# A change to a kernel

A Trainium2 kernel in raw Bass. Each change is traced through the code before it is run; then its result is given, and at the end why.

## The inputs

From the reference program:

~~~python
D_MODEL = 1024
BATCH = 1
SEQ = 256
DEPTH = 1
HEAD_DIM = 64
ROPE_DIM = HEAD_DIM // 4
ROPE_THETA = 500000.0
DIFF_HEADS = 4
DIFF_V_DIM = 2 * HEAD_DIM
NSA_HEADS = 8
NSA_KV_HEADS = 2
NSA_GROUP = NSA_HEADS // NSA_KV_HEADS
N_BRANCH = 3
CMP_BLOCK = 32
CMP_STRIDE = 16
CMP_HIDDEN = 4 * HEAD_DIM
SEL_BLOCK = 64
SEL_TOP_N = 16
WINDOW = 512
D_FF = 2816
Q_BLOCK = 128
SEL_Q_CHUNK = 64
MIX_WIDTH = DIFF_HEADS * DIFF_V_DIM + NSA_HEADS * HEAD_DIM
IN_SIZES = (DIFF_HEADS * 2 * HEAD_DIM, DIFF_HEADS * 2 * HEAD_DIM, DIFF_HEADS * DIFF_V_DIM,
            NSA_HEADS * HEAD_DIM) + (NSA_KV_HEADS * HEAD_DIM,) * 6 + (NSA_HEADS * N_BRANCH,)
IN_WIDTH = sum(IN_SIZES)
EPS = 1e-6
NEG_INF = -1e30
FORCE_SCORE = 1e9
DEPTH_2 = 2
ATTN_HEADS = 16
ATTN_KV_HEADS = 4
ATTN_GROUP = ATTN_HEADS // ATTN_KV_HEADS
ATTN_HEAD_DIM = 64
ATTN_Q_DIM = ATTN_HEADS * ATTN_HEAD_DIM
ATTN_KV_DIM = ATTN_KV_HEADS * ATTN_HEAD_DIM
ATTN_IN_DIM = ATTN_Q_DIM + 2 * ATTN_KV_DIM
WINDOW_2 = 128
def setup_inputs(seed=0):
    out = dict(first_inputs(seed))
    for name, value in second_inputs(seed + 1).items():
        if name != "x":
            out[name + "_2"] = value
    return out
def setup_inputs(seed=0):
    import zlib
    import numpy as np
    out = dict(_drawn_inputs(seed))
    spreads = {}
    factors = {'lambda_k1': 8.0,
     'lambda_q2': 8.0,
     'cmp_pe_k': 8.0,
     'attn_q_gain_2': 7.648,
     'attn_k_gain_2': 8.0,
     'gdn_norm_2': 3.486,
     'ffn_conv_b_2': 5.572,
     'attn_sinks_2': 8.0}
    for name, (base, spread) in spreads.items():
        noise = np.random.default_rng([zlib.crc32(name.encode()), seed]).standard_normal(out[name].shape)
        drawn = base * np.exp(spread * noise) if base else spread * noise
        out[name] = jnp.asarray(drawn.astype(out[name].dtype))
    for name, factor in factors.items():
        out[name] = (out[name] * factor).astype(out[name].dtype)
    return out
~~~

## The kernel

This version passes the check below. Parts that the changes do not touch are left out, as marked.

~~~python
from contextlib import ExitStack
import numpy as _np
import concourse.bass as bass
from concourse import mybir
SEQ, D = 256, 1024
ITEM = 2048
EPS = 1e-6
NEG = -1e30
MIX_Q_ORDER = [0, 4, 1, 5, 2, 6, 3, 7]
ATT_Q_ORDER = [8 * p + 4 * a + j for p in range(2) for j in range(4) for a in range(2)]
ATT_HEADS = [4 * g + h for g in range(4) for h in (0, 2, 1, 3)]
LEVELS = [32, 64]
# ... lines 13 to 17 left out
COUNTS = [("ff1", 33), ("mix_in", 15), ("mix_out", 4), ("ff2", 33), ("att_in", 6), ("att_out", 4),
          ("glu1", 36), ("gdn_qkv", 16), ("gdn_z", 8), ("gdn_out", 8), ("glu2", 36)]
FIRST, N_ITEMS = {}, 0
for _name, _n in COUNTS:
# ... lines 22 to 29 stand in the diff
MIX_ORDER = [9, 0, 1, 2, 3, 11, 12, 13, 14, 4, 5, 6, 7, 8, 10]
TURN_AT = [3, 4, 5, 6, 10, 11, 12]
def two_blocks(nc, ins, out):
# ... lines 33 to 35 left out
    with ctx:
        def sb(name, shape, dt=f32):
            return ctx.enter_context(nc.sbuf_tensor(name, shape, dt))
        def sem(name):
            return ctx.enter_context(nc.semaphore(name))
# ... lines 41 to 45 left out
        aT_hi = sb("aT_hi", [128, 8, SEQ], f32r)
        aT_lo = sb("aT_lo", [128, 8, SEQ], f32r)
# ... lines 48 to 52 left out
        xn = sb("xn", [128, 2, D])
        post_gain = sb("post_gain", [128, D])
        par = sb("par", [128, sum(PARAMS.values())])
        con = sb("con", [128, sum(CONSTS.values())])
# ... lines 57 to 63 stand in the diff
                if n == name:
                    return buffer[:, at:at + width]
                at += width
# ... lines 67 to 76 left out
        ident = C("ident")
        gains = P("gains").rearrange("p (n k) -> p n k", k=8)
        bank = [ctx.enter_context(nc.psum_tensor(f"bank{i}", [128, 512], f32)) for i in range(8)]
# ... lines 80 to 98 left out
        proj = room(2, 2816)
# ... lines 100 to 142 left out
        small_T = xn[0:32, 1, 768:1024]
        at = [0]
        def small(*shape):
            n = 1
# ... lines 147 to 153 stand in the diff
        sumsq = small(4)
        rstd = small(2)
        lam = small(8)
        gates = small(2, 24)
# ... lines 158 to 169 left out
        beta = small(2, 16)
        head_rstd = small(40)
        qk_rstd = head_rstd[:, 0:32]
        decay = small(2, 16)
# ... lines 174 to 179 stand in the diff
        rate = small(16)
        masks = sb("masks", [128, 3, 512], bf16)
        ident_b = sb("ident_b", [128, 128], bf16)
        pos_i = sb("pos_i", [128, 2], mybir.dt.int32)
# ... lines 184 to 186 left out
        post_gain_loaded, stored = sem("post_gain_loaded"), sem("stored")
        w_hi_done, w_lo_done, item_done = sem("w_hi_done"), sem("w_lo_done"), sem("item_done")
        dve_step, act_step, pool_step = sem("dve_step"), sem("act_step"), sem("pool_step")
        x_ready = sem("x_ready")
        squares_ready, variance_ready, rstd_ready = sem("squares_ready"), sem("variance_ready"), sem("rstd_ready")
        rows_ready, turned, turned_hi, turned_lo = sem("rows_ready"), sem("turned"), sem("turned_hi"), sem("turned_lo")
# ... lines 193 to 198 stand in the diff
        keys_zeroed, v_padded = sem("keys_zeroed"), sem("v_padded")
# ... lines 200 to 202 left out
        gates_ready, gates_tanh = sem("gates_ready"), sem("gates_tanh")
# ... lines 204 to 253 left out
        def projections(p):
            return sum(b < 11 for b in MIX_ORDER[:p])
# ... lines 256 to 267 left out
        def turned_bank(name, j):
            if name == "gdn_out0":
                return bank[(0, 1, 4, 5)[j]]
            return bank[4 + j] if name in NORMS or name == "gdn_out1" else bank[j]
        def heads_squared(t):
# ... lines 273 to 278 stand in the diff
            def pair(m, q):
# ... lines 280 to 294 left out
        def _(sp):
# ... lines 296 to 300 left out
            for s in range(3):
                sp.dma_start(raw[:, s, :], ins["weights"][s]).then_inc(slot_loaded[s], 16)
            sp.wait_ge(con_loaded, 16)
            sp.dma_start(con[:, 128:], ins["consts"][:, 128:]).then_inc(con_loaded, 16)
            with sp.Fori(1, N_ITEMS // 3) as r:
                for s in range(3):
                    sp.wait_ge(w_lo_done, 3 * r + s - 2)
                    item = ins["weights"][bass.ds(3 * r + s, 1), :, :]
                    sp.dma_start(raw[:, s, :], item.rearrange("a p n -> p (a n)")).then_inc(slot_loaded[s], 16)
            for i in range(N_ITEMS // 3 * 3, N_ITEMS):
                sp.wait_ge(w_lo_done, i - 2)
                sp.dma_start(raw[:, i % 3, :], ins["weights"][i]).then_inc(slot_loaded[i % 3], 16)
            for t in range(2):
                sp.wait_ge(x_ready, 2 * len(NORMS) + t - 1)
# ... lines 315 to 317 left out
        def _(pe):
            def exact(to, w, left, start, stop, moving_w=False):
                w_parts, l_parts = w, left
                pairs = [(w_parts[0], l_parts[0]), (w_parts[0], l_parts[1]), (w_parts[1], l_parts[0])]
                for n, (a, b) in enumerate(pairs):
                    lhsT, rhs = (b, a) if moving_w else (a, b)
                    last = nc.tensor.matmul(to, lhsT, rhs, start=start and n == 0, stop=stop and n == 2)
                return last
            def weights(i, a, b):
                return w_hi[:, i % 3, a:b], w_lo[:, i % 3, a:b]
            def left(k, a=0, b=SEQ):
                if k >= 8:
                    return hT_hi[:, k - 8, a:b], hT_lo[:, k - 8, a:b]
                return aT_hi[:, k, a:b], aT_lo[:, k, a:b]
            def keep_clock(to, n):
                for _ in range(n):
                    nc.tensor.matmul(to[:, :], ident, con[:, 0:512], start=True, stop=True)
            def turn_rows(name, source):
                def turn(t, k):
                    to = turned_bank(name, k // 2)[:, 256 * (k % 2) + 128 * t:256 * (k % 2) + 128 * t + 128]
# ... lines 338 to 352 stand in the diff
                    pe.wait_ge(o_normed, j // 2 + 1)
                else:
                    pe.wait_ge(o_last, 1)
                if j in (4, 5):
                    pe.wait_ge(turned_lo, turn("gdn_out0") + j - 1)
# ... lines 358 to 361 left out
                for k in range(2):
                    for t in range(2):
                        rows = slice(2048 + 128 * (2 * j + k), 2176 + 128 * (2 * j + k))
# ... lines 365 to 367 left out
            def ffn(name):
                n_tiles, conv, f0 = FFNS[name]
                turn_rows(name, xn)
                def tile(f, i, q):
                    pe.wait_ge(w_lo_done, i + 1 + 6 * q)
# ... lines 373 to 375 left out
                    for part in range(2):
                        for k in range(8):
                            at = 1024 * part + 128 * k
                            if f == 0 and part == 0 and k % 2 == 0:
                                pe.wait_ge(turned_lo, turn(name) + k // 2 + 1)
# ... lines 381 to 403 stand in the diff
                                 kk == 0, kk == 7)
# ... lines 405 to 411 left out
            def project_out(name, halves=1):
                parts = 2 * halves
                for h in range(2):
                    for q in range(parts):
                        i = FIRST[name] + parts * h + q
                        pe.wait_ge(w_lo_done, i + 1)
                        for t in range(2):
                            for n in range(4):
                                kk = 4 * q + n
                                if h == 0 and halves == 1 and t == 0 and kk % 2 == 0:
                                    pe.wait_ge(turned_lo, turn(name) + kk // 2 + 1)
                                if h == 0 and halves == 1 and t == 1 and kk == 0:
                                    pe.wait_ge(turned_lo, turn(name) + 3)
                                if h == 0 and halves == 2 and n == 0 and t == 0:
                                    pe.wait_ge(turned_lo, turn("gdn_out0") + 2 * q + 2)
# ... lines 427 to 432 left out
                            if t == 0 and h == 1 and q == parts - 1:
                                last.then_inc(y_done, 1)
                        last.then_inc(item_done, 1)
# ... lines 436 to 438 left out
            def turn_heads(layer, b, to):
# ... lines 440 to 443 left out
                for j in range(2):
                    for t in range(2):
                        at = 128 * (2 * b + j)
# ... lines 447 to 463 stand in the diff
                    t, h0, count = groups[n]
# ... lines 465 to 517 left out
                for n in range(len(groups)):
# ... lines 519 to 526 left out
                    if layer == "mix_in" and n == 14:
                        for t in range(2):
                            pe.wait_ge(diff_normed, t + 1)
                        for j in range(2):
                            for k in (2 * j, 2 * j + 1):
                                for t in range(2):
                                    at = 256 * (k % 2) + 128 * t
                                    last = nc.tensor.transpose(bank[j][:, at:at + 128],
                                                               xn[:, t, 128 * k:128 * k + 128], ident)
# ... lines 536 to 544 stand in the diff
                        pe.wait_ge(w_lo_done, i + 1)
# ... lines 546 to 551 left out
                        last.then_inc(item_done, 1)
                    if p == 1:
                        project_small(0, 24)
                        pe.wait_ge(c_twice, 1)
                        for kv in range(2):
                            for g in range(2):
                                for t in range(2):
                                    at = 512 * t + 256 * kv + 128 * g
# ... lines 560 to 565 left out
                    if p == 3:
                        pe.wait_ge(gates_tanh, 1)
# ... lines 568 to 605 left out
                pe.wait_ge(copied, 11)
            def compressed_products():
# ... lines 608 to 612 left out
                for g in range(2):
                    for h in range(2):
                        last = nc.tensor.matmul(bank[1][0:15, 64 * g:64 * g + 64],
                                                hidden2[:, 2 + h, 15 * g:15 * g + 15], w2v[:, h, :],
# ... lines 617 to 624 stand in the diff
                    turn_heads("att_in", b, [3, 7])
                pe.wait_ge(heads_copied, 12)
                pe.wait_ge(copied, 17)
            z_chunks = [0]
            def z_part(n):
                for c in range(z_chunks[0], z_chunks[0] + n):
                    i, t, kk = c // 16, c % 16 // 8, c % 8
                    if c % 16 == 0:
                        pe.wait_ge(w_lo_done, FIRST["gdn_z"] + i + 1)
# ... lines 634 to 640 left out
                    if c % 16 == 15:
                        last.then_inc(item_done, 1)
# ... lines 643 to 872 left out
            def delta_last():
# ... lines 874 to 883 left out
                new_second(3)
# ... lines 885 to 897 stand in the diff
            ffn("glu1")
            turn_rows("gdn_qkv", xn)
# ... lines 900 to 912 left out
        def _(act):
            done = [0]
            def link(instruction):
                done[0] += 1
                instruction.then_inc(act_step, 1)
                act.wait_ge(act_step, done[0])
            def split(i, r=0):
                if i >= N_ITEMS:
                    return
                act.wait_ge(slot_loaded[i % 3], 16 * (i // 3 + 1) + 16 * r)
                if i >= 3:
                    act.wait_ge(item_done, i - 2 + 3 * r)
                nc.scalar.activation(w_hi[:, i % 3, :], raw[:, i % 3, :], ACT.Copy).then_inc(w_hi_done, 1)
# ... lines 926 to 942 left out
            def norm_squares(name):
                n = NORMS.index(name)
                for t in range(2):
                    if n == 0:
                        act.wait_ge(x_loaded[t], 16)
                    else:
                        act.wait_ge(x_ready, 2 * n + t - 1)
                    nc.scalar.activation(xn[:, t, :], x[:, t, :], ACT.Square, accum_out=sumsq[:, t:t + 1])\
                        .then_inc(squares_ready, 1)
            def pre_norm(name):
                norm_squares(name)
                n = NORMS.index(name)
                if n == 0:
                    split(0)
                turn_out(name, lambda k: gains[:, n, k:k + 1])
                if n == 0:
                    split(1)
                split(FIRST[name] + 2)
                if n == 0:
                    set_up()
            def ffn(name):
                n_tiles, conv, f0 = FFNS[name]
                pre_norm(name)
                def tile(f, i, q):
                    gate = bank[4 + f % 4][:, 0:256]
                    act.wait_ge(item_done, i + 1 + 6 * q)
                    tanh_of = gate
                    if conv:
# ... lines 971 to 973 left out
                        nc.scalar.activation(f_gate[:, f % 2, :], gate, ACT.Identity,
                                             scale=at_tile(tap, f, q, 2), bias=at_tile(bias, f, q))\
                            .then_inc(gate_scaled, 1)
# ... lines 977 to 987 stand in the diff
                if tap is None:
                    return table[:, bass.ds(f + 4 * q, 1)]
                return table[:, bass.ds(f + 4 * q, 1), tap:tap + 1].rearrange("p a b -> p (a b)")
            def results_done(name, t):
                if t == 0:
# ... lines 993 to 1008 stand in the diff
                source = bank[banks[b % len(banks)]][:, :].rearrange("p (j c) -> p j c", j=2)
                if layer == "mix_in" and b in (2, 3):
# ... lines 1011 to 1013 left out
                else:
                    at = 2 * b if b < 2 or layer == "att_in" else 2 * b - 4
# ... lines 1016 to 1020 left out
                nc.scalar.activation(to[1][64:128], source[64:128], ACT.Copy, scale=scales[b])\
                    .then_inc(heads_copied, 1)
            def mixer_projection():
# ... lines 1024 to 1030 stand in the diff
                            act.wait_ge(c_turned, kv + 1)
                            rows = bank[kv][:, :].rearrange("p (g c) -> p g c", g=2)
                            nc.scalar.activation(blockT[0:64, kv, :, :], rows[0:64, :, :], ACT.Copy)
                            nc.scalar.activation(blockT[64:128, kv, :, 0:255], rows[64:128, :, 1:256], ACT.Copy)\
# ... lines 1035 to 1042 stand in the diff
                        act.wait_ge(c_gelu_arg, 1)
                        nc.scalar.activation(hidden2[:, :, 0:30], hidden2[:, :, 0:30], ACT.Tanh,
                                             scale=0.7978845608028654).then_inc(c_tanh, 1)
                    if p == 12:
                        for t in range(2):
                            act.wait_ge(c_masked, t + 1)
                            nc.scalar.activation(cmp_s[:, t], cmp_s[:, t], ACT.Exp).then_inc(c_expo, 1)
# ... lines 1050 to 1056 stand in the diff
                            act.wait_ge(head_sums, p - 1)
                        nc.scalar.activation(squares_of(p), proj[:, :, 256 * p:256 * p + 256], ACT.Square)\
# ... lines 1059 to 1067 left out
            def diff_squared(t):
                act.wait_ge(pv_done, (1, 7)[t])
                nc.scalar.activation(heads_squared(t), bank[t][:, :], ACT.Square).then_inc(diff_squares, 1)
# ... lines 1071 to 1227 left out
            def set_up():
# ... lines 1229 to 1234 left out
                nc.scalar.activation(trig[:, 1, :], trig[:, 0, :], ACT.Sin)
# ... lines 1236 to 1251 stand in the diff
            splits(FIRST["att_out"], 3)
            ffn("glu1")
            pre_norm("gdn_qkv")
# ... lines 1255 to 1274 left out
        def _(pool):
            steps = [0]
            def link(instruction):
                steps[0] += 1
                instruction.then_inc(pool_step, 1)
                pool.wait_ge(pool_step, steps[0])
            def pad_values(heads_before, blocks_before, first):
                pool.wait_ge(heads_ready, heads_before)
                link(nc.gpsimd.memset(v_pad, 0.0))
                pool.wait_ge(copied, blocks_before)
# ... lines 1285 to 1289 left out
            def power(n, value, result):
                pool.wait_ge(variance_ready, n + 1)
                nc.gpsimd.tensor_tensor(result, value, half[:, 0:1].broadcast_to(result.shape), ALU.pow)\
                    .then_inc(rstd_ready, 1)
            def load_post_gain(n):
                if n:
                    pool.wait_ge(x_ready, 2 * n)
                pool.dma_start(post_gain[:, :], ins["post_gains"][n:n + 1, :].broadcast_to((128, D)))\
                    .then_inc(post_gain_loaded, 16)
            link(nc.gpsimd.memset(half, -0.5))
            load_post_gain(0)
            powers = [0]
# ... lines 1302 to 1310 stand in the diff
                for p in range(5):
# ... lines 1312 to 1332 left out
            pool.wait_ge(rstd_ready, 2)
            link(nc.gpsimd.memset(z_silu[64:128, 2:4, :], 0.0))
            link(nc.gpsimd.memset(z_silu[0:64, 6:8, :], 0.0))
            link(nc.gpsimd.memset(heads[64:128, 8:11:2, :], 0.0))
# ... lines 1337 to 1343 stand in the diff
                power_of(r16[:, t, 0:4], r16[:, t, 0:4])
            post_norm()
# ... lines 1346 to 1352 stand in the diff
            pre_norm()
# ... lines 1354 to 1363 left out
            nc.gpsimd.tensor_copy(masks[:, 1, :].rearrange("p (h c) -> p h c", h=4), spread(C("after"), 4, 1))
# ... lines 1365 to 1396 left out
        def _(dve):
            chain = [0]
            def link(instruction):
                chain[0] += 1
                instruction.then_inc(dve_step, 1)
                dve.wait_ge(dve_step, chain[0])
            def split(i, r=0):
                if i >= N_ITEMS:
                    return
                dve.wait_ge(w_hi_done, i + 1 + 3 * r)
                nc.vector.tensor_tensor(w_lo[:, i % 3, :], raw[:, i % 3, :], w_hi[:, i % 3, :].bitcast(f32),
                                        ALU.subtract).then_inc(w_lo_done, 1)
            powers = [0]
            def power_of(instruction):
                powers[0] += 1
                instruction.then_inc(variance_ready, 1)
                dve.wait_ge(rstd_ready, powers[0])
            def turn_out(name, scale, banks=range(4)):
                n = TURNS.index(name)
                hi, lo = (hT_hi, hT_lo) if name == "gdn_out1" else (aT_hi, aT_lo)
                for j in banks:
# ... lines 1418 to 1426 left out
                    last.then_inc(turned_lo, 1)
            def pre_norm(name):
                n = NORMS.index(name)
                for t in range(2):
                    dve.wait_ge(squares_ready, 2 * n + t + 1)
                    power_of(nc.vector.tensor_scalar(rstd[:, t:t + 1], sumsq[:, t:t + 1], 1.0 / D, EPS,
                                                     ALU.mult, ALU.add))
                    nc.vector.tensor_scalar(xn[:, t, :], x[:, t, :], rstd[:, t:t + 1], None, ALU.mult)\
                        .then_inc(rows_ready, 1)
                if n == 0:
                    split(0)
                if name in ("ff2", "glu1", "glu2"):
                    split(FIRST[name] + 1)
                turn_out(name, lambda k: gains[:, n, k:k + 1])
                if n == 0:
                    split(1)
# ... lines 1443 to 1472 stand in the diff
                        dve.wait_ge(y_done, RESULTS.index(name) + 1)
                    else:
                        dve.wait_ge(item_done, FIRST[name] + dict(COUNTS)[name])
                    nc.vector.tensor_tensor(x[:, t, 0:512], x[:, t, 0:512], bank[2 * t][:, :], ALU.add)
                    nc.vector.tensor_tensor(x[:, t, 512:1024], x[:, t, 512:1024], bank[2 * t + 1][:, :], ALU.add)\
                        .then_inc(x_ready, 1)
            def at_tile(table, f, q, tap):
                return table[:, bass.ds(f + 4 * q, 1), tap:tap + 1].rearrange("p a b -> p (a b)")
            def ffn(name):
                n_tiles, conv, f0 = FFNS[name]
# ... lines 1483 to 1485 left out
                def tile(f, i, q):
# ... lines 1487 to 1498 left out
                                                   ALU.add, ALU.mult).then_inc(silu_step, 1)
# ... lines 1500 to 1511 stand in the diff
                v = proj[:, :, 256 * b:256 * b + 256].rearrange("p t (h d) -> p t h d", d=64)
                x1, x2 = v[:, :, :, 0:8], v[:, :, :, 8:16]
                at = 64 * (b % 3)
# ... lines 1515 to 1521 left out
            def mixer_projection():
                table = C("rope").rearrange("p (f t c) -> p f t c", f=2, t=2)
                for p, b in enumerate(MIX_ORDER):
# ... lines 1525 to 1528 left out
                    split(FIRST["mix_in"] + p + 3)
                    if b < 7:
# ... lines 1531 to 1536 stand in the diff
                                mixed[:, 512 * t:512 * t + 512].rearrange("p (a m d) -> p a m d", a=4, m=2),
                                spread(proj[:, t, 2304:2560].rearrange("p (a d) -> p a d", a=4), 2))
# ... lines 1539 to 1542 left out
                    if p == 2:
                        compressed_blocks()
                        dve.wait_ge(gates_tanh, 1)
# ... lines 1546 to 1555 left out
                    if p in (6, 8):
                        kv = (p - 6) // 2
                        dve.wait_ge(item_done, FIRST["mix_in"] + p + 1)
# ... lines 1559 to 1897 left out
            def set_up():
                dve.wait_ge(setup_hi, 1)
                nc.vector.tensor_tensor(ws_lo[:, :, :], P("small").rearrange("p (k c) -> p k c", c=56),
                                        ws_hi[:, :, :].bitcast(f32), ALU.subtract).then_inc(setup_done, 1)
# ... lines 1902 to 1905 left out
                for m in (1, 2):
                    rows = masks[:, m, :].rearrange("p (h a c) -> p h a c", h=2, a=2)
                    if m == 2:
                        nc.vector.tensor_copy(rows[:, :, 0, :], spread(C("before"), 2, 1))
                    nc.vector.tensor_copy(rows[:, :, 1, :], spread(C("causal"), 2, 1)).then_inc(setup_done, 1)
# ... lines 1911 to 1936 left out
                link(nc.vector.tensor_scalar(neg_sinks, P("sinks"), -1.0, None, ALU.mult))
# ... lines 1938 to 1945 stand in the diff
            for i in range(FIRST["mix_out"], FIRST["mix_out"] + 2):
# ... lines 1947 to 1954 stand in the diff
            for i in range(FIRST["att_out"], FIRST["att_out"] + 2):
                split(i + 3)
            plain_sum("att_out")
# ... lines 1958 to 1996 left out
    for block in _pack_columns(w, 256):
# ... lines 1998 to 2026 left out
    small = _np.concatenate([gl, gdn[:, 6144:]], 1).reshape(8, 128, 56).transpose(1, 0, 2)
# ... lines 2028 to 2035 left out
    gains = [a["ff1_norm_pre"][0], a["mix_norm_pre"][0], a["ff2_norm_pre"][0], a["mixer_norm_2"][0],
             a["ffn_norm_2"][0], a["mixer_norm_2"][1], a["ffn_norm_2"][1]]
# ... lines 2038 to 2087 left out
    stream, small = _stream(a)
# ... lines 2089 to 2104 left out
~~~

## The check

Each version is built for the chip and then run in the instruction-level simulator with its race detector on. The run must end, and the outputs must be finite and agree with the reference within bounds. A version can fail by a data race, a semaphore race, a deadlock, NaN or inf, wrong values, a read of memory that it has not written, or a refusal by the build. The simulator fills memory that was never written with NaN and refuses most reads of bytes that still belong to an earlier tile. The race detector takes semaphore waits and drains, with what follows from them, as order. Queue order serves between TensorE's matmuls and transposes, except in the row-tile case below; on another engine it does not order a compute instruction's write after an earlier compute instruction's read, whatever the distance. It also counts as data races, when nothing orders them, two engines on one PSUM bank and 32-partition quadrant, reads included; two matmuls from different row tiles of one tiling mode into one bank and quadrant; and two Pool instructions in which different Q7 cores both read or both write the same 16 partitions, the cores being counted from each operand's start partition. A wait on an engine's compute instruction covers its earlier compute instructions. Most reads of SBUF or PSUM bytes last written under another tensor's name are refused, padding included.

## Change 1, to the kernel above

~~~diff
--- before.py
+++ after.py
@@ -22,8 +22,12 @@
     FIRST[_name] = N_ITEMS
     N_ITEMS += _n
 FFNS = {"ff1": (22, False, 0), "ff2": (22, False, 22), "glu1": (24, True, 44), "glu2": (24, True, 68)}
-TURNS = ["ff1", "mix_in", "mix_out", "ff2", "att_in", "att_out", "glu1", "gdn_qkv", "gdn_out0", "gdn_out1", "glu2"]
+TURNS = ["ff1", "mix_out", "ff2", "att_out", "glu1", "gdn_qkv", "gdn_out0", "gdn_out1", "glu2"]
 NORMS = ["ff1", "mix_in", "ff2", "att_in", "glu1", "gdn_qkv", "glu2"]
+BEHIND = {"ff1": "mix_in", "ff2": "att_in"}
+HALVED = ["mix_in", "att_in"]
+SCALED_ROWS = ["ff1", "ff2", "glu1", "gdn_qkv", "glu2"]
+RAW_POWERS = {"mix_in": 6, "att_in": 16}
 RESULTS = ["ff1", "mix_out", "ff2", "att_out", "glu1", "gdn_out", "glu2"]
 Z_GATE_AT = [6, 9, 13, 20, 25]
 Z_SPLIT_AT = [7, 11, 14, 22, 30]
@@ -57,7 +61,7 @@
         ws_hi = sb("ws_hi", [128, 8, 56], f32r)
         ws_lo = sb("ws_lo", [128, 8, 56], f32r)
         arena = sb("arena", [128, 15872])
-        stat = sb("stat", [128, 848])
+        stat = sb("stat", [128, 852])
         def columns(buffer, table, name):
             at = 0
             for n, width in table.items():
@@ -147,7 +151,7 @@
             for s in shape:
                 n *= s
             at[0] += n
-            assert at[0] <= 848, at[0]
+            assert at[0] <= 852, at[0]
             flat = stat[:, at[0] - n:at[0]]
             return flat if len(shape) == 1 else flat.rearrange("p (a b) -> p a b", b=shape[1])
         half = small(16)
@@ -174,6 +178,8 @@
         decay_sum = small(2, 16)
         decay_exp = small(2, 16)
         decay_rest = small(16)
+        row_rstd = small(2)
+        half_row_rstd = small(2)
         neg_decay_exp = small(16)
         neg_sum = small(2, 16)
         beta_rows = small(32)
@@ -193,6 +199,8 @@
         gate_scaled, gate_conv, gate_tanh = sem("gate_scaled"), sem("gate_conv"), sem("gate_tanh")
         hid_ready, hid_hi, hid_lo = sem("hid_ready"), sem("hid_hi"), sem("hid_lo")
         y_done = sem("y_done")
+        y_scaled, gate_rows = sem("y_scaled"), sem("gate_rows")
+        half_turned, half_hi, half_lo = sem("half_turned"), sem("half_hi"), sem("half_lo")
         y_squares, conv_step, silu_step = sem("y_squares"), sem("conv_step"), sem("silu_step")
         setup_hi, setup_done = sem("setup_hi"), sem("setup_done")
         copied = sem("copied")
@@ -273,6 +281,10 @@
             return proj[:, t, 0:512]
         def turn(name):
             return 4 * TURNS.index(name)
+        def halves(name, t, k=0):
+            return 8 * HALVED.index(name) + 4 * t + k // 2
+        def half_bank(t, k):
+            return bank[2 * t + k // 4][:, 128 * (k % 4):128 * (k % 4) + 128]
         block = ctx.enter_context(nc.Block())
         def ffn_order(engine, name, tile, down):
             pairs, i0 = FFNS[name][0] // 2, FIRST[name]
@@ -338,15 +350,21 @@
                     return nc.tensor.transpose(to, source[:, t, 128 * k:128 * k + 128], ident)
                 if name != "ff1":
                     pe.wait_ge(con_loaded, 32)
-                    keep_clock(bank[4], 8 if name in ("mix_in", "ff2", "att_in") else 4)
+                    keep_clock(bank[4], 8 if name == "ff2" else 4)
                 for t in range(2):
-                    pe.wait_ge(rows_ready, 2 * NORMS.index(name) + t + 1)
+                    pe.wait_ge(rows_ready, 2 * SCALED_ROWS.index(name) + t + 1)
                     for k in range(8):
                         last = turn(t, k)
                         if t == 1 and k % 2:
                             last.then_inc(turned, 1)
                 if name != "ff1":
                     keep_clock(bank[0], 1)
+            def turn_half(name, t):
+                pe.wait_ge(x_ready, 2 * NORMS.index(name) + t - 1)
+                for k in range(8):
+                    last = nc.tensor.transpose(half_bank(t, k), x[:, t, 128 * k:128 * k + 128], ident)
+                    if k % 2:
+                        last.then_inc(half_turned, 1)
             def turn_gated(j):
                 name, at = ("gdn_out0", j) if j < 4 else ("gdn_out1", j - 4)
                 if j < 6:
@@ -381,23 +399,29 @@
                             last = exact(to[:, 256 * part:256 * part + 256], weights(i, at, at + 128), left(k),
                                          k == 0, k == 7)
                     last.then_inc(item_done, 1)
+                def down_rows(m, i, t):
+                    for h in range(2):
+                        for j in range(2):
+                            f = 2 * m + j
+                            last = exact(bank[2 * t + h][:, :], weights(i, 1024 * j + 512 * h, 1024 * j + 512 * h + 512),
+                                         left(8 + f % 4, 128 * t, 128 * t + 128), f == 0, f == n_tiles - 1, True)
+                    return last
                 def down(m, i, q):
                     pe.wait_ge(w_lo_done, i + 1 + 6 * q)
                     pe.wait_ge(hid_lo, f0 + 2 * m + 2 + 4 * q)
-                    for y in range(4):
-                        t, h = y // 2, y % 2
-                        for j in range(2):
-                            f = 2 * m + j
-                            last = exact(bank[y][:, :], weights(i, 1024 * j + 512 * h, 1024 * j + 512 * h + 512),
-                                         left(8 + f % 4, 128 * t, 128 * t + 128), f == 0, f == n_tiles - 1, True)
-                        if f == n_tiles - 1 and y == 1:
-                            last.then_inc(y_done, 1)
-                    last.then_inc(item_done, 1)
+                    final = m == n_tiles // 2 - 1
+                    last = down_rows(m, i, 0)
+                    if final:
+                        last.then_inc(y_done, 1)
+                    if name in BEHIND and m == n_tiles // 2 - 2:
+                        return
+                    if name in BEHIND and final:
+                        down_rows(m - 1, i - 1, 1).then_inc(item_done, 1)
+                    down_rows(m, i, 1).then_inc(item_done, 1)
                 ffn_order(pe, name, tile, down)
             def first_use(i, kk, first):
-                for name in ("mix_in", "att_in", "gdn_qkv"):
-                    if i == FIRST[name] and first and kk % 2 == 0:
-                        pe.wait_ge(turned_lo, turn(name) + kk // 2 + 1)
+                if i == FIRST["gdn_qkv"] and first and kk % 2 == 0:
+                    pe.wait_ge(turned_lo, turn("gdn_qkv") + kk // 2 + 1)
             def project_small(a, b):
                 for kk in range(8):
                     last = exact(bank[7][0:b - a, 0:SEQ], (ws_hi[:, kk, a:b], ws_lo[:, kk, a:b]), left(kk),
@@ -447,17 +471,35 @@
                         last = nc.tensor.transpose(bank[to[b % len(to)]][:, 256 * j + 128 * t:256 * j + 128 * t + 128],
                                                    proj[:, t, at:at + 128], ident)
                 last.then_inc(heads_turned, 1)
+            def project_rows(i, n, t):
+                for kk in range(8):
+                    last = exact(bank[4 + n % 3][:, 256 * t:256 * t + 256],
+                                 weights(i, 256 * kk, 256 * kk + 256), left(kk, 128 * t, 128 * t + 128),
+                                 kk == 0, kk == 7, True)
+                return last
             def project_block(i, n, count_before):
                 pe.wait_ge(w_lo_done, i + 1)
-                if n >= 3:
-                    pe.wait_ge(copied, count_before + n - 2)
+                pe.wait_ge(copied, count_before + n - 2)
                 for t in range(2):
-                    for kk in range(8):
-                        first_use(i, kk, t == 0)
-                        last = exact(bank[4 + n % 3][:, 256 * t:256 * t + 256],
-                                     weights(i, 256 * kk, 256 * kk + 256), left(kk, 128 * t, 128 * t + 128),
-                                     kk == 0, kk == 7, True)
+                    last = project_rows(i, n, t)
                 last.then_inc(item_done, 1)
+            def project_early(name, n, t):
+                i = FIRST[name] + n
+                pe.wait_ge(w_lo_done, i + 1)
+                for kk in range(8):
+                    if n == 0 and kk % 2 == 0:
+                        pe.wait_ge(half_lo, halves(name, t, kk) + 1)
+                    last = exact(bank[4 + n % 3][:, 256 * t:256 * t + 256],
+                                 weights(i, 256 * kk, 256 * kk + 256), left(kk, 128 * t, 128 * t + 128),
+                                 kk == 0, kk == 7, True)
+                if t == 1:
+                    last.then_inc(item_done, 1)
+            def first_rows(name):
+                turn_half(name, 0)
+                project_early(name, 0, 0)
+                project_early(name, 1, 0)
+                turn_half(name, 1)
+                project_early(name, 2, 0)
             def attention(layer):
                 groups, base, units, u_base = GROUPS[layer], GROUPS_BEFORE[layer], UNITS[layer], UNITS_BEFORE[layer]
                 def scores(n):
@@ -536,9 +578,12 @@
                             last.then_inc(diff_turned, 1)
                 values(len(units) - 1)
             def mixer_projection():
+                first_rows("mix_in")
                 for p, b in enumerate(MIX_ORDER):
                     i = FIRST["mix_in"] + p
-                    if b < 11:
+                    if p < 3:
+                        project_early("mix_in", p, 1)
+                    elif b < 11:
                         project_block(i, projections(p), 0)
                     else:
                         kv, part = (b - 11) // 2, (b - 11) % 2
@@ -617,8 +662,12 @@
                                                 start=h == 0, stop=h == 1)
                 last.then_inc(c_products, 1)
             def attention_projection():
+                first_rows("att_in")
                 for p in range(6):
-                    project_block(FIRST["att_in"] + p, p, 11)
+                    if p < 3:
+                        project_early("att_in", p, 1)
+                    else:
+                        project_block(FIRST["att_in"] + p, p, 11)
                     if p >= 3:
                         turn_heads("att_in", p - 3, [3, 7])
                 for b in (3, 4):
@@ -885,13 +934,11 @@
                 out_second(3)
             pe.wait_ge(con_loaded, 16)
             ffn("ff1")
-            turn_rows("mix_in", xn)
             pe.wait_ge(setup_done, 3)
             mixer_projection()
             attention("mix_in")
             project_out("mix_out")
             ffn("ff2")
-            turn_rows("att_in", xn)
             attention_projection()
             attention("att_in")
             project_out("att_out")
@@ -977,11 +1024,15 @@
                         act.wait_ge(gate_conv, f0 - 44 + f + 1 + 4 * q)
                         tanh_of = f_gate[:, f % 2, :]
                     nc.scalar.activation(f_tanh[:, f % 2, :], tanh_of, ACT.Tanh, scale=0.5).then_inc(gate_tanh, 1)
-                    split(i + 3, 2 * q)
+                    late_split = name in BEHIND and f == n_tiles - 1
+                    if not late_split:
+                        split(i + 3, 2 * q)
                     act.wait_ge(hid_ready, f0 + f + 1 + 4 * q)
                     nc.scalar.activation(hT_hi[:, f % 4, :], f_hid[:, f % 2, :], ACT.Copy).then_inc(hid_hi, 1)
+                    if late_split:
+                        split(i + 3)
                 def down(m, i, q):
-                    if m < n_tiles // 2 - 1:
+                    if m < n_tiles // 2 - 1 - (name in BEHIND):
                         split(i + 3, 2 * q)
                 ffn_order(act, name, tile, down)
             def at_tile(table, f, q, tap=None):
@@ -993,16 +1044,41 @@
                     act.wait_ge(y_done, RESULTS.index(name) + 1)
                 else:
                     act.wait_ge(item_done, FIRST[name] + dict(COUNTS)[name])
-            def post_squares(name):
-                for y in range(4):
+            def post_squares(name, both=(0, 1)):
+                for y in range(2 * both[0], 2 * both[-1] + 2):
                     results_done(name, y // 2)
                     nc.scalar.activation(xn[:, y // 2, 512 * (y % 2):512 * (y % 2) + 512], bank[y][:, :], ACT.Square,
                                          accum_out=sumsq[:, y:y + 1]).then_inc(y_squares, 1)
-            def copy_block(i, n, block):
+            def turn_half(name, t):
+                n = NORMS.index(name)
+                for k in range(8):
+                    if k % 2 == 0:
+                        act.wait_ge(half_turned, halves(name, t, k) + 1)
+                    last = nc.scalar.activation(aT_hi[:, k, 128 * t:128 * t + 128], half_bank(t, k), ACT.Copy,
+                                                scale=gains[:, n, k:k + 1])
+                    if k % 2:
+                        last.then_inc(half_hi, 1)
+            def row_squares(name, t):
+                act.wait_ge(x_ready, 2 * NORMS.index(name) + t - 1)
+                nc.scalar.activation(xn[:, t, :], x[:, t, :], ACT.Square, accum_out=sumsq[:, t:t + 1])\
+                    .then_inc(squares_ready, 1)
+            def into_halves(result, name):
+                post_squares(result, (0,))
+                split(FIRST[name] + 1)
+                turn_half(name, 0)
+                post_squares(result, (1,))
+                split(FIRST[name] + 2)
+                turn_half(name, 1)
+                row_squares(name, 0)
+                row_squares(name, 1)
+            def copy_block(layer, i, n, block):
                 act.wait_ge(item_done, i + 1)
-                nc.scalar.activation(proj[:, :, 256 * block:256 * block + 256],
-                                     bank[4 + n % 3][:, :].rearrange("p (t c) -> p t c", t=2), ACT.Copy)\
-                    .then_inc(copied, 1)
+                act.wait_ge(rstd_ready, RAW_POWERS[layer])
+                for t in range(2):
+                    last = nc.scalar.activation(proj[:, t, 256 * block:256 * block + 256],
+                                                bank[4 + n % 3][:, 256 * t:256 * t + 256], ACT.Copy,
+                                                scale=row_rstd[:, t:t + 1])
+                last.then_inc(copied, 1)
             def copy_heads(layer, b, banks):
                 scales, before = HEAD_BANKS[layer]
                 act.wait_ge(heads_turned, before + b + 1)
@@ -1024,7 +1100,7 @@
                 for p, b in enumerate(MIX_ORDER):
                     i = FIRST["mix_in"] + p
                     if b < 11:
-                        copy_block(i, projections(p), b)
+                        copy_block("mix_in", i, projections(p), b)
                     split(i + 3)
                     if p == 1:
                         for kv in range(2):
@@ -1035,8 +1111,11 @@
                                 .then_inc(c_copied, 1)
                     if p == 2:
                         act.wait_ge(gates_ready, 1)
-                        nc.scalar.activation(gates, bank[7][:, 0:64].rearrange("p (t c) -> p t c", t=2)[:, :, 0:24],
-                                             ACT.Tanh, scale=0.5).then_inc(gates_tanh, 1)
+                        act.wait_ge(gate_rows, 1)
+                        for t in range(2):
+                            last = nc.scalar.activation(gates[:, t, :], bank[7][:, 32 * t:32 * t + 24], ACT.Tanh,
+                                                        scale=half_row_rstd[:, t:t + 1])
+                        last.then_inc(gates_tanh, 1)
                     if p in TURN_AT:
                         copy_heads("mix_in", TURN_AT.index(p), [7])
                     if p == 9:
@@ -1050,7 +1129,7 @@
             def attention_projection():
                 for p in range(6):
                     i = FIRST["att_in"] + p
-                    copy_block(i, p, p)
+                    copy_block("att_in", i, p, p)
                     if p < 5:
                         act.wait_ge(copied, 11 + p + 1)
                         if p >= 2:
@@ -1236,16 +1315,14 @@
                 nc.scalar.activation(trig[:, 2, :], trig[:, 0, :], ACT.Sin, scale=0.5).then_inc(trig_done, 1)
             act.wait_ge(par_loaded, 32)
             ffn("ff1")
-            post_squares("ff1")
-            pre_norm("mix_in")
+            into_halves("ff1", "mix_in")
             mixer_projection()
             attention("mix_in")
             turn_out("mix_out", nsa_scale, range(2, 4))
             splits(FIRST["mix_out"], 3)
             post_squares("mix_out")
             ffn("ff2")
-            post_squares("ff2")
-            pre_norm("att_in")
+            into_halves("ff2", "att_in")
             attention_projection()
             attention("att_in")
             turn_out("att_out", lambda k: 1.0)
@@ -1302,9 +1379,9 @@
             def power_of(value, result):
                 power(powers[0], value, result)
                 powers[0] += 1
-            def pre_norm():
+            def pre_norm(to=rstd):
                 for t in range(2):
-                    power_of(rstd[:, t:t + 1], rstd[:, t:t + 1])
+                    power_of(rstd[:, t:t + 1], to[:, t:t + 1])
             def post_norm():
                 pre_norm()
             def norm_heads():
@@ -1337,7 +1414,7 @@
             nc.gpsimd.memset(heads[0:64, 9:12:2, :], 0.0).then_inc(keys_zeroed, 1)
             pool.wait_ge(keys_zeroed, 1)
             post_norm()
-            pre_norm()
+            pre_norm(row_rstd)
             load_post_gain(1)
             pad_values(7, 11, 2560)
             for t in range(2):
@@ -1346,7 +1423,7 @@
             pre_norm()
             load_post_gain(2)
             post_norm()
-            pre_norm()
+            pre_norm(row_rstd)
             norm_heads()
             pad_values(12, 17, 1280)
             pre_norm()
@@ -1443,30 +1520,48 @@
                 split(FIRST[name] + 2)
                 if n == 0:
                     set_up()
+            def add_normed(n, factor, t):
+                dve.wait_ge(post_gain_loaded, 16 * (n + 1))
+                dve.wait_ge(y_squares, 4 * n + 2 * t + 2)
+                r = rstd[:, t:t + 1]
+                link(nc.vector.tensor_tensor(r, sumsq[:, 2 * t:2 * t + 1], sumsq[:, 2 * t + 1:2 * t + 2], ALU.add))
+                powers[0] += 1
+                nc.vector.tensor_scalar(r, r, 1.0 / D / factor ** 2, EPS / factor ** 2, ALU.mult, ALU.add)\
+                    .then_inc(variance_ready, 1)
+                for h in range(2):
+                    c = slice(512 * h, 512 * h + 512)
+                    last = nc.vector.tensor_tensor(xn[:, t, c], bank[2 * t + h][:, :], post_gain[:, c], ALU.mult)
+                last.then_inc(y_scaled, 1)
+                dve.wait_ge(y_scaled, 2 * n + t + 1)
+                dve.wait_ge(rstd_ready, powers[0])
+                nc.vector.scalar_tensor_tensor(x[:, t, :], xn[:, t, :], r, x[:, t, :], ALU.mult, ALU.add)\
+                    .then_inc(x_ready, 1)
             def post_norm(layer, n, factor):
-                dve.wait_ge(post_gain_loaded, 16 * (n + 1))
-                def variance(t):
-                    dve.wait_ge(y_squares, 4 * n + 2 * t + 2)
-                    r = rstd[:, t:t + 1]
-                    link(nc.vector.tensor_tensor(r, sumsq[:, 2 * t:2 * t + 1], sumsq[:, 2 * t + 1:2 * t + 2], ALU.add))
+                for t in range(2):
+                    add_normed(n, factor, t)
+            def turn_half(name, t):
+                n = NORMS.index(name)
+                for k in range(8):
+                    if k % 2 == 0:
+                        dve.wait_ge(half_hi, halves(name, t, k) + 1)
+                    rows = slice(128 * t, 128 * t + 128)
+                    last = nc.vector.scalar_tensor_tensor(aT_lo[:, k, rows], half_bank(t, k), gains[:, n, k:k + 1],
+                                                          aT_hi[:, k, rows].bitcast(f32), ALU.mult, ALU.subtract)
+                    if k % 2:
+                        last.then_inc(half_lo, 1)
+            def into_halves(name, norm, factor):
+                n = NORMS.index(name)
+                add_normed(norm, factor, 0)
+                split(FIRST[name] + 1)
+                turn_half(name, 0)
+                add_normed(norm, factor, 1)
+                split(FIRST[name] + 2)
+                turn_half(name, 1)
+                for t in range(2):
+                    dve.wait_ge(squares_ready, 2 * n + t + 1)
                     powers[0] += 1
-                    nc.vector.tensor_scalar(r, r, 1.0 / D / factor ** 2, EPS / factor ** 2, ALU.mult, ALU.add)\
+                    nc.vector.tensor_scalar(rstd[:, t:t + 1], sumsq[:, t:t + 1], 1.0 / D, EPS, ALU.mult, ALU.add)\
                         .then_inc(variance_ready, 1)
-                    return powers[0]
-                root = variance(0)
-                for t in range(2):
-                    dve.wait_ge(rstd_ready, root)
-                    for h in range(2):
-                        c = slice(512 * h, 512 * h + 512)
-                        last = nc.vector.scalar_tensor_tensor(xn[:, t, c], bank[2 * t + h][:, :], rstd[:, t:t + 1],
-                                                              post_gain[:, c], ALU.mult, ALU.mult)
-                    last.then_inc(dve_step, 1)
-                    chain[0] += 1
-                    step = chain[0]
-                    if t == 0:
-                        root = variance(1)
-                    dve.wait_ge(dve_step, step)
-                    nc.vector.tensor_tensor(x[:, t, :], x[:, t, :], xn[:, t, :], ALU.add).then_inc(x_ready, 1)
             def plain_sum(name):
                 for t in range(2):
                     if t == 0:
@@ -1500,12 +1595,16 @@
                     dve.wait_ge(silu_step, f0 + f + 1 + 4 * q)
                     nc.vector.scalar_tensor_tensor(f_hid[:, f % 2, :], f_tanh[:, f % 2, :], 0.5, up,
                                                    ALU.mult, ALU.mult).then_inc(hid_ready, 1)
-                    split(i + 3, 2 * q)
+                    late_split = name in BEHIND and f == n_tiles - 1
+                    if not late_split:
+                        split(i + 3, 2 * q)
                     dve.wait_ge(hid_hi, f0 + f + 1 + 4 * q)
                     nc.vector.tensor_tensor(hT_lo[:, f % 4, :], f_hid[:, f % 2, :],
                                             hT_hi[:, f % 4, :].bitcast(f32), ALU.subtract).then_inc(hid_lo, 1)
+                    if late_split:
+                        split(i + 3)
                 def down(m, i, q):
-                    if m < n_tiles // 2 - 1:
+                    if m < n_tiles // 2 - 1 - (name in BEHIND):
                         split(i + 3, 2 * q)
                 ffn_order(dve, name, tile, down)
             def rope(b, cos, sin):
@@ -1531,6 +1630,8 @@
                         dve.wait_ge(copied, projections(p) + 1)
                         rope(b, table[:, 0], table[:, 1])
                     if p == 0:
+                        dve.wait_ge(rstd_ready, RAW_POWERS["mix_in"])
+                        nc.vector.tensor_scalar(half_row_rstd, row_rstd, 0.5, None, ALU.mult).then_inc(gate_rows, 1)
                         dve.wait_ge(copied, 1)
                         for t in range(2):
                             last = nc.vector.tensor_copy(
@@ -1938,8 +2039,7 @@
             dve.wait_ge(con_loaded, 16)
             dve.wait_ge(par_loaded, 32)
             ffn("ff1")
-            post_norm("ff1", 0, 0.5)
-            pre_norm("mix_in")
+            into_halves("mix_in", 0, 0.5)
             mixer_projection()
             attention("mix_in")
             turn_out("mix_out", nsa_scale, range(2, 4))
@@ -1947,8 +2047,7 @@
                 split(i + 3)
             post_norm("mix_out", 1, 1.0)
             ffn("ff2")
-            post_norm("ff2", 2, 0.5)
-            pre_norm("att_in")
+            into_halves("att_in", 2, 0.5)
             attention_projection()
             attention("att_in")
             turn_out("att_out", lambda k: 1.0)
~~~

### Trace

1. Hunks in order.
- `TURNS` loses mix_in and att_in; new `BEHIND`, `HALVED`, `SCALED_ROWS`, `RAW_POWERS` {6, 16}.
- `stat` 848 to 852; `row_rstd`, `half_row_rstd`, 2 columns each.
- New semaphores `y_scaled`, `gate_rows`, `half_turned`, `half_hi`, `half_lo`.
- `halves`, `half_bank` (banks 2t, 2t+1).
- PE: `turn_rows` counts by `SCALED_ROWS`; `turn_half` transposes `x`; `down` defers the t=1 rows of item m=9; `project_early`, `first_rows` write banks 4 to 6; two `turn_rows` calls go.
- ACT: split order, `turn_half`, `row_squares`, `into_halves`, `copy_block` scaled by `row_rstd`, gate Tanh scaled by `half_row_rstd`.
- Pool: two `pre_norm` calls write `row_rstd`.
- DVE: `add_normed`, `turn_half`, `into_halves`, split order, `half_row_rstd`.

2. Constants. DVE powers: ff1 pre 1, 2; ff1 post 3, 4; mix_in 5, 6, matching `RAW_POWERS` 6. Pool then does 2 `r16` powers (7, 8), post (9, 10), pre ff2 (11, 12), post (13, 14), `pre_norm(row_rstd)` (15, 16), matching 16. `rows_ready` now rises only in DVE `pre_norm` for the five `SCALED_ROWS`, two each, so `2 * index + t + 1` fits. `squares_ready` still rises twice for each entry of `NORMS`, through `row_squares` for the halved ones. `y_scaled` targets are 1, 2 (n=0), 3, 4 (n=1), 5, 6 (n=2).

3. Split order at the end of ff1, F = 33. `ffn_order` is left out in part; 33 items with tile 21 splitting i+3 place tiles 20, 21 at items 29, 30 and downs at 31, 32. Before: tile 21 split 33, down m=9 split 34, `pre_norm` split 35. Now: tile 21 splits 33 late, down m=9 does not split (`m < 11 - 1 - 1`), `into_halves` splits 34 and 35. Every item is still split once and in order.

4. Can the deferred `item_done` deadlock? ACT `split(34)` waits `item_done` ≥ 32. PE down m=9 returns after t=0. Down m=10 waits `w_lo_done` ≥ 33, which DVE gave in tile 20, and `hid_lo` ≥ 22. It runs t=0, raises `y_done`, runs `down_rows(9, 31, 1)` (count 32), then `down_rows(10, 32, 1)` (count 33). None of these needs split 34. Slot 31 % 3 = 1 is overwritten by split 34 only after count 32, so the late read of item 31 is covered. Accumulation in banks 2, 3 keeps the order f = 18, 19, 20, 21.

5. Is there a cycle in `into_halves`? PE `turn_half(0)` needs `x_ready` ≥ 1, from `add_normed(0)`, which needs `y_squares` 2 and the pool power 3. `project_early(1, 0)` needs `w_lo_done` 35: DVE `split(34)` follows `add_normed(0)`. PE `turn_half(1)` needs `x_ready` 2 from `add_normed(1)`, which follows DVE `turn_half(0)` and ACT `post_squares(1)`. ACT `split(35)` needs `item_done` 33, already given. `project_early(2, 0)` needs `w_lo_done` 36 from DVE `split(35)`, before DVE `turn_half(1)`. The chain has no loop.

6. Banks 0 and 1 before the transposes. ACT squares read them and raise `y_squares`; DVE waits on it, reads them, and raises `x_ready` later. PE `turn_half` waits `x_ready`, so the transposes come after both readers. The same holds for banks 2 and 3 with t=1.

7. Banks 0 and 1 during the transposes. `half_bank(0, k)` is `bank[0]` for k = 0 to 3 at columns 128k, and `bank[1]` for k = 4 to 7, all 128 partitions. PE issues the eight transposes with no wait between them, and `if k % 2: last.then_inc(half_turned, 1)` gives count 1 after k=1, 2 after k=3, 3 after k=5, 4 after k=7. ACT at k=0 waits `half_turned` ≥ `halves("mix_in", 0, 0) + 1` = 1, then reads `bank[0][:, 0:128]` and `bank[0][:, 128:256]`. PE's transposes k=2 and k=3 write `bank[0][:, 256:512]`. Does anything order ACT's read at k=0 against them? Count 1 covers k=0 and k=1 only, and PE waits on nothing from ACT before k=2. The Trainium skill, page "PSUM — Partial Sum Buffer", states that two engines on one bank and quadrant collide even at disjoint columns, and the check counts that as a data race. The pair is unordered on every schedule. It repeats at k=4 (wait 3) against transposes k=6, 7 in bank 1.

8. For contrast, the retained `turn_rows` places k // 2 in its own bank and raises `turned` at `t == 1 and k % 2`, when that bank's four writes are complete. The new layout packs four k into a bank while signalling every two, which is what opens the gap in step 7.

9. ACT against DVE on the same banks. DVE at k=0 waits `half_hi` ≥ 1, raised after ACT's k=1, and reads `bank[0][:, 0:256]` in two instructions. ACT meanwhile reads k=2, 3 from `bank[0]` after waiting only on `half_turned` 2. Two engines read one bank with no order between them, a second race of the same kind that arises just after the first.

10. Banks 4 to 6 in `project_early`. The removed `turn_rows("mix_in")` took its `rows_ready` wait and its `keep_clock` with it. The gate and up readers of tiles 18 to 21 precede `hid_lo` 22, which PE waited on in the final down. Each t half starts with `kk == 0` after the other half's group is complete, so clearing the written-bits loses no partial sum. `copy_block` waits `item_done` i+1, raised at t=1, after all writes to that bank.

11. `aT_hi`, `aT_lo`. Their last PE readers are the ff1 tiles, earlier on PE than the transposes that raise `half_turned`. `left(kk, ...)` reads follow `half_lo`, which covers `half_hi`. `project_small` comes after p=0's t=1 waits.

12. `rstd`, `sumsq`, `xn`. `row_squares(0)` rewrites `sumsq[:, 0]` and `xn[:, 0]` after `x_ready`, which follows the DVE reads of both. `row_squares(1)` writes `sumsq[:, 1]`, read in `add_normed(0)`, covered by `x_ready` 2. DVE's rewrite of `rstd[:, t]` waits `squares_ready`, which follows the `x_ready` of the instruction that read `r`. Pool's power writes `row_rstd` before `rstd_ready` 6, which both ACT and DVE wait for; `half_row_rstd` is covered by `gate_rows`.

13. Legality and values. Each new DVE instruction takes one PSUM input. Projections are linear in each row, so scaling by `row_rstd` at the copy matches the earlier norm, and the gate scale 0.5 × rstd matches too. The readers of `copied` in the omitted lines are not printed.

14. Weighing. Counts, split order and deadlock checks close. The bank conflict of step 7, ACT reading `bank[0]` after `half_turned` 1 while PE's transposes k=2, 3 write it, is certain on the printed lines and comes at the end of ff1, before step 9's conflict. The forecast is a data race reported as a PSUM bank conflict.

Verdict before the run: it fails with a data race (chance of passing: 6 in 100).

### Result

The version failed with a data race.

~~~text
PsumBankConflict: PSUM bank conflict (core 0): Activation READ(bank0) and the earlier PE WRITE(bank0) both use PSUM bank 0, partitions 0-31, and nothing orders them: the earlier instruction is PE instruction #1340 and engine Activation is only synchronized with PE instructions through #1338.
Prior Instruction I-793 :  PE Matmult out=[dt.float32@bank0_set+384:[[512, 128], [1, 128]]] in=[dt.float32@con_set:[[1168, 128], [1, 128]], dt.float32@residual_set+384:[[2048, 128], [1, 128]]] start_tensor_calc=True stop_tensor_calc=True is_transpose=True tile_size=(128, 128) tile_position=(0, 0)  update:S[half_turned]++1
Current Instruction I-7052 : ACT Activation wait:S[half_turned]>=1 out=[dt.float32r@aT_hi_set:[[2048, 128], [1, 128]]] in=[dt.float32@bank0_set:[[512, 128], [1, 128]], 0, dt.float32@par_set+8:[[1674, 128], [1, 1]], 0] func=ActivationFunctionType.Copy 
~~~

## Trying a fix

Step 7 of the trace found it: ACT instruction I-7052 waits for `half_turned` 1 and reads `bank0`, while I-793, PE instruction #1340 at column 384, is the k=3 transpose. Activation is synchronized only through #1338, k=1. Step 9 names the same slip in DVE's `half_hi` wait, mended too.

~~~diff
--- before.py
+++ after.py
@@ -1053,6 +1053,6 @@
                 n = NORMS.index(name)
                 for k in range(8):
-                    if k % 2 == 0:
-                        act.wait_ge(half_turned, halves(name, t, k) + 1)
+                    if k % 4 == 0:
+                        act.wait_ge(half_turned, halves(name, t, k) + 2)
                     last = nc.scalar.activation(aT_hi[:, k, 128 * t:128 * t + 128], half_bank(t, k), ACT.Copy,
                                                 scale=gains[:, n, k:k + 1])
@@ -1543,6 +1543,6 @@
                 n = NORMS.index(name)
                 for k in range(8):
-                    if k % 2 == 0:
-                        dve.wait_ge(half_hi, halves(name, t, k) + 1)
+                    if k % 4 == 0:
+                        dve.wait_ge(half_hi, halves(name, t, k) + 2)
                     rows = slice(128 * t, 128 * t + 128)
                     last = nc.vector.scalar_tensor_tensor(aT_lo[:, k, rows], half_bank(t, k), gains[:, n, k:k + 1],
~~~

Each reader now takes a bank only when its four blocks are complete: counts 2 and 4 for a half, so PE, ACT and DVE follow one another on it. The first wait for `half_lo` 4 or 8 still precedes later PE use of those banks. Totals stay four per half, and PE's eight transposes need nothing from ACT midway, so no deadlock appears. The remaining risk is a hidden fault, such as other users of `xn` or `rstd` in lines left out. Chance of passing: 77 in 100.

The patched version passed the check.

The run confirms that the new waits close both overlaps in `turn_half` and leave no deadlock; it was not made on a chip. The patch cures the fault: each reader takes a bank only after its four blocks are complete. It gives up the hand-over after every two blocks within a bank, while the two banks of a half still overlap. Giving each pair k // 2 a bank of its own, in `half_bank`, is another place to mend, but the first half would need two more free banks while banks 2 and 3 still hold the other half's results. No run tested the ACT and DVE hunks apart.

## Why change 1 failed

The rule comes from the Trainium skill, page "PSUM — Partial Sum Buffer": two engines on one bank and 32-partition quadrant collide even at disjoint columns. A chip would be harmed where the accesses overlap in time: that page reports `PSUM_COLLISION` and wrong data for colliding reads (not run). Before the change `turn_rows` gave each pair k // 2 a bank of its own, so an increment of `turned` marked a finished bank.

The trace in hindsight. The forecast was right, and step 7 decided it. Step 9's second conflict was not reached by the run, and the patched version closes it too. Step 13's first sentence is too wide: several new DVE instructions, such as the one that writes `half_row_rstd`, take no PSUM input; what holds is that none takes more than one. Step 2's count of 16, step 3's item numbers 29 to 32, and step 10's claim on the gate and up readers rested partly on left-out lines. The patched version differs only in the waits of the two `turn_half` functions on ACT and DVE, so in the simulator it settles that the remaining semaphore counts and the split order work, that there is no deadlock, and that the values agree within bounds.

To carry over. When a change signals part of a run of TensorE writes into PSUM so that another engine can start reading early, compare each read with every TensorE write and every other engine's access in the same bank and 32-partition quadrant, even at other columns: each such pair must be ordered one way or the other.
